# A change to a kernel

A Trainium2 kernel in Tile. Each change is traced through the code before it is run; then its result is given, and at the end why.

## The inputs

From the reference program:

~~~python
D_MODEL = 1024
BATCH = 1
SEQ = 512
DEPTH = 1
CONV_CH = D_MODEL // 2
CONV_WIDTH = 31
N_HEADS = 8
HEAD_DIM = 64
ATTN_WIDTH = N_HEADS * HEAD_DIM
D_FF = ((8 * D_MODEL // 3 + 255) // 256) * 256
Q_BLOCK = 128
EPS = 1e-6
COL_SIZES = (2 * CONV_CH,
             ATTN_WIDTH,
             ATTN_WIDTH,
             ATTN_WIDTH,
             N_HEADS,
             D_MODEL,
             D_MODEL)
IN_COLS = sum(COL_SIZES)
COL_SPLITS = tuple(int(s) for s in np.cumsum(COL_SIZES)[:-1])
kernel_name = "hybrid_conformer_conv_fox_attention_swiglu"
_drawn_inputs = setup_inputs
def setup_inputs(seed: int = 0) -> dict:
    key = jax.random.key(seed)
    ks = jax.random.split(key, 20)
    f32 = jnp.float32
    def nrm(k, shape, fan_in):
        return jax.random.normal(k, shape, f32) * fan_in ** -0.5
    def gain(k, shape):
        return 1.0 + 0.02 * jax.random.normal(k, shape, f32)
    return {
        "x": jax.random.normal(ks[0], (BATCH, SEQ, D_MODEL), f32),
        "g_mix": gain(ks[1], (DEPTH, D_MODEL)),
        "w_in": nrm(ks[2], (DEPTH, D_MODEL, IN_COLS), D_MODEL),
        "b_forget": jax.random.uniform(ks[3], (DEPTH, N_HEADS), f32, 2.0, 5.0),
        "w_dw": nrm(ks[4], (DEPTH, CONV_WIDTH, CONV_CH), CONV_WIDTH),
        "b_dw": 0.02 * jax.random.normal(ks[5], (DEPTH, CONV_CH), f32),
        "g_conv_ln": gain(ks[6], (DEPTH, CONV_CH)),
        "b_conv_ln": 0.02 * jax.random.normal(ks[7], (DEPTH, CONV_CH), f32),
        "w_conv_out": nrm(ks[8], (DEPTH, CONV_CH, D_MODEL), CONV_CH),
        "g_q": gain(ks[9], (DEPTH, HEAD_DIM)),
        "g_k": gain(ks[10], (DEPTH, HEAD_DIM)),
        "w_attn_out": nrm(ks[11], (DEPTH, ATTN_WIDTH, D_MODEL), ATTN_WIDTH),
        "w_out": nrm(ks[12], (DEPTH, D_MODEL, D_MODEL), D_MODEL),
        "g_ffn": gain(ks[13], (DEPTH, D_MODEL)),
        "w_ffn_in": nrm(ks[14], (DEPTH, D_MODEL, 2 * D_FF), D_MODEL),
        "w_ffn_out": nrm(ks[15], (DEPTH, D_FF, D_MODEL), D_FF),
    }
def setup_inputs(seed=0):
    import zlib
    import numpy as np
    out = dict(_drawn_inputs(seed))
    spreads = {}
    factors = {'g_mix': 5.522,
     'b_dw': 10.492,
     'g_conv_ln': 20.209,
     'b_conv_ln': 48.698,
     'g_q': 8.0,
     'g_k': 8.0,
     'g_ffn': 10.351}
    for name, (base, spread) in spreads.items():
        noise = np.random.default_rng([zlib.crc32(name.encode()), seed]).standard_normal(out[name].shape)
        drawn = base * np.exp(spread * noise) if base else spread * noise
        out[name] = __import__('jax').numpy.asarray(drawn.astype(out[name].dtype))
    for name, factor in factors.items():
        out[name] = (out[name] * factor).astype(out[name].dtype)
    return out
~~~

## The kernel

This version passes the check below. Parts that the changes do not touch are left out, as marked.

~~~python
from contextlib import ExitStack, contextmanager
import concourse.bass as bass
import concourse.tile as tile
from concourse import mybir
from concourse._compat import with_exitstack
from concourse.masks import make_causal_mask, make_identity, make_upper_triangular
F32 = mybir.dt.float32
F32R = mybir.dt.float32r
BF16 = mybir.dt.bfloat16
AF = mybir.ActivationFunctionType
ALU = mybir.AluOpType
AX = mybir.AxisListType
P = 128
S = 512
NT = S // P
D = 1024
KT = D // P
CC = 512
NJ = CC // P
CW = 31
H = 8
HD = 64
AW = H * HD
DFF = 2816
NF = DFF // P
EPS = 1e-6
NEG = -1e30
A1, A2, Q0, K0, V0, GA0, GB0 = 0, 512, 1024, 1536, 2048, 2568, 3592
@with_exitstack
def hybrid_layer(ctx, tc, x, g_mix, w_in, b_forget, w_dw, b_dw, g_ln, b_ln, w_conv_out,
                 g_q, g_k, w_attn_out, w_out, g_ffn, w_ffn_in, w_ffn_out, out):
    nc = tc.nc
    A, G = nc.scalar, nc.gpsimd
    x, out = x[0], out[0]
    w_in, w_conv_out, w_attn_out = w_in[0], w_conv_out[0], w_attn_out[0]
    w_out, w_ffn_in, w_ffn_out = w_out[0], w_ffn_in[0], w_ffn_out[0]
    keep = ctx.enter_context(tc.tile_pool(name="keep", bufs=1))
    wp = ctx.enter_context(tc.tile_pool(name="wp", bufs=2))
    big = ctx.enter_context(tc.tile_pool(name="big", bufs=1))
    sm = ctx.enter_context(tc.tile_pool(name="sm", bufs=4))
    ps = ctx.enter_context(tc.tile_pool(name="ps", bufs=4, space=bass.MemoryType.PSUM))
    side = tc.alloc_tile_pool(name="side", bufs=1, side="right", reuse_waits="tile")
    ctx.enter_context(tc.manual_schedule())
    def acc(n=512):
        return ps.tile([P, n], F32, tag="acc", name="acc")
    def mx(n=512):
        return ps.tile([P, n], F32, tag="mx", name="mx")
    def slot(dt=F32, name="s2"):
        return big.tile([P, 542], dt, tag="s2", bufs=26, name=name)
    def g8(dt=F32, name="g8"):
        return side.tile([P, 4, 512], dt, tag="g8", bufs=5, name=name)
    def x4(dt=F32, name="x4"):
        return big.tile([P, D], dt, tag="x4", bufs=4, name=name)
    def wk(dt=F32, name="wk"):
        return big.tile([P, 512], dt, tag="wk", bufs=4, name=name)
    def split(hi, lo, src):
        A.copy(hi, src)
        V.tensor_tensor(lo, src, hi.bitcast(F32), op=ALU.subtract)
    class Line:
        now = 0
        threads = []
# ... lines 62 to 65 left out
        def pe_adds(cls, ns):
            cls.pe += ns
            while cls.filler and cls.ve <= cls.pe - cls.margin:
                ve = cls.ve
                if next(cls.filler, True):
                    cls.filler = None
                cls.ve += min(ve - cls.pe, 0)
        @classmethod
        def ve_adds(cls, ns):
            cls.ve = max(cls.ve, cls.pe) + ns
        @classmethod
        def spawn(cls, gen, delay=0, order=0):
            th = [cls.now + delay, gen, order]
            cls.threads.append(th)
            return th
        @classmethod
        def step(cls, th):
            try:
                th[0] = cls.now + next(th[1])
            except StopIteration:
                cls.threads.remove(th)
        @classmethod
        def tick(cls):
            cls.now += 1
            for th in sorted(cls.threads, key=lambda th: th[2]):
                while th in cls.threads and th[0] <= cls.now:
                    cls.step(th)
        @classmethod
        def join(cls, *ths):
            for th in ths:
                while th in cls.threads:
                    cls.pe = max(cls.pe, cls.ve)
                    cls.step(th)
    class Clocked:
        def __init__(self, engine, adds):
            self.engine, self.adds = engine, adds
        def __getattr__(self, name):
            f = getattr(self.engine, name)
            def call(out, *args, **kw):
                n = 1
                for d in out.shape[1:]:
                    n *= d
                self.adds(name, n, args)
                return f(out, *args, **kw)
            return call
    def v_adds(name, n, args):
        if name in ("tensor_reduce", "bn_stats"):
            n = 512
        Line.ve_adds((66 + n * (8 if name == "reciprocal" else 1)) / 0.96 + 20)
    def t_adds(name, n, args):
        if name == "transpose":
            Line.pe_adds(56 if args[0].dtype == F32R else 107)
        else:
            Line.pe_adds(max(n / 2.4, 107) if args[0].dtype == F32R else n / 0.6)
    V, T = Clocked(nc.vector, v_adds), Clocked(nc.tensor, t_adds)
    plan = []
    def add_group(w, kt, nk, c0, n, pair=None):
        first = len(plan)
        for k0 in range(0, kt, nk):
            plan.append(dict(w=w, k0=k0, nk=nk, c0=c0, n=n, pair=pair))
        return range(first, len(plan))
    ga1 = [add_group(w_in, KT, 4, A1 + j * P, P, A2 + j * P) for j in range(2)]
    ga2 = add_group(w_in, KT, 2, A1 + 256, 256, A2 + 256)
    gq = add_group(w_in, KT, 2, Q0, 512)
# ... lines 130 to 132 left out
    gg = [add_group(w_in, KT, 2, (GA0, GB0)[wh] + g * 512, 512) for wh, g in order_g]
    gya = [add_group(w_attn_out, 4, 2, g * 512, 512) for g in range(2)]
    gyc = [add_group(w_conv_out, 4, 2, g * 512, 512) for g in range(2)]
    go = [add_group(w_out, KT, 2, c * 512, 512) for c in range(2)]
    RAW = 3
    by_dma = [*range(gq[0], gg[0][0]), *range(gg[1][0], gg[-1][-1] + 1)]
    loaded, ready = [], []
    def halves(d):
        return [(0, d["c0"])] + ([(d["n"], d["pair"])] if d["pair"] is not None else [])
    def w_rows(d, c0):
        rows = d["w"][d["k0"] * P:(d["k0"] + d["nk"]) * P, :].rearrange("(k p) c -> p k c", p=P)
        return rows[:, :, c0:c0 + d["n"]]
    def load(i):
        while len(loaded) <= min(i, len(plan) - 1):
            d = plan[len(loaded)]
            n = d["n"]
            cols = n * (1 if d["pair"] is None else 2)
            raw = wp.tile([P, d["nk"], cols], F32, tag="raw", bufs=RAW, name="wraw")
            for at, c0 in halves(d):
                nc.sync.dma_start(raw[:, :, at:at + n], w_rows(d, c0))
            loaded.append(raw)
    def prepare(i):
        while len(ready) <= min(i, len(plan) - 1):
# ... lines 156 to 158 left out
            hi = wp.tile(list(raw.shape), F32R, tag="whi", bufs=3, name="whi")
            lo = wp.tile(list(raw.shape), F32R, tag="wlo", bufs=3, name="wlo")
# ... lines 161 to 169 left out
    def chunk(i):
        prepare(i + 2)
        load(i + 2 + RAW)
        d = plan[i]
        return ready[i][0], ready[i][1], d["k0"], d["nk"]
    def mm3(o, l_hi, l_lo, r_hi, r_lo, first, last):
        T.matmul(o, l_hi, r_hi, start=first, stop=False)
        T.matmul(o, l_hi, r_lo, start=False, stop=False)
        T.matmul(o, l_lo, r_hi, start=False, stop=last)
    def t_block(o, ch, col, r_of, k_end, passes=(0, 1, 2), by_k=True):
        hi, lo, k0, nk = ch
        if by_k and passes == (0, 1, 2):
            order = [(kk, p) for kk in range(nk) for p in passes]
        else:
            order = [(kk, p) for p in passes for kk in range(nk)]
        for kk, p in order:
            T.matmul(o, (hi, hi, lo)[p][:, kk, col:col + P], r_of(k0 + kk)[p == 1],
                     start=k0 + kk == 0 and p == 0, stop=k0 + kk == k_end and p == 2)
    def t_group(group, cols, r_of, done, before=None):
        bank = [acc() for _ in cols]
        k_end = plan[group[-1]]["k0"] + plan[group[-1]]["nk"] - 1
        for i in group:
            ch = chunk(i)
            if before:
                before(i)
            for s, col in enumerate(cols):
                t_block(bank[s], ch, col, r_of, k_end)
                if i == group[-1]:
                    done(s, bank)
                Line.tick()
    def n_group(group, l_of, done, tail=1, accs=acc):
        n = plan[group[0]]["n"]
        bank = [accs(n) for _ in range(NT)]
        k_end = plan[group[-1]]["k0"] + plan[group[-1]]["nk"] - 1
        def one(ch, t):
            hi, lo, k0, nk = ch
            for kk in range(nk):
                l_hi, l_lo = l_of(k0 + kk, t)
                mm3(bank[t], l_hi, l_lo, hi[:, kk, :], lo[:, kk, :], k0 + kk == 0, k0 + kk == k_end)
        body, last = group[:len(group) - tail], group[len(group) - tail:]
        for i in body:
            ch = chunk(i)
            for t in range(NT):
                one(ch, t)
                Line.tick()
        prepare(last[0] + 2)
        load(last[0] + 2 + RAW)
        chs = [ready[i] + (plan[i]["k0"], plan[i]["nk"]) for i in last]
        todo = [(t, ch) for t in range(NT) for ch in chs]
        for t, ch in todo:
            one(ch, t)
            if t == NT - 1 and (tail == 1 or ch is not chs[-1]):
                prepare(last[0] + 3 + [c is ch for c in chs].index(True))
            if ch is chs[-1]:
                done(t, bank[t])
            Line.tick()
    def gain_row(g, queue):
        rows = [slot(name="grow")[0:1, :512] for _ in range(2)]
        for c, r_ in enumerate(rows):
            queue.dma_start(r_, g[:, c * 512:(c + 1) * 512])
        return rows
    def gain_bcast(row, bank):
        res = []
        for c in range(2):
            b_ = bank()
            T.matmul(b_, onesr.bitcast(F32)[0:1, :], row[c], start=True, stop=True)
            res.append(b_)
        return res
    row = gain_row(g_mix, nc.sync)
    onesr = keep.tile([P, P], F32R, name="onesr")
    V.memset(onesr.bitcast(F32), 1.0)
    ident = keep.tile([P, P], F32, name="ident")
    make_identity(nc, ident)
    nhalf = keep.tile([P, 32], F32, name="nhalf")
    V.memset(nhalf, -0.5)
    xt = [x4(name=f"x{t}") for t in range(NT)]
    def load_x(t):
        for c in (0, 512):
            nc.sync.dma_start(xt[t][:, c:c + 512], x[t * P:(t + 1) * P, c:c + 512])
# ... lines 249 to 255 left out
    hT_hi = side.tile([P, KT, S], F32R, name="hT_hi")
    hT_lo = side.tile([P, KT, S], F32R, name="hT_lo")
    def rstd(ss, scale, n=1):
        ms = sm.tile([P, n], F32, tag=f"ms{n}", bufs=4 if n == 1 else 2, name="ms")
        V.tensor_scalar(ms, ss, scale, EPS, op0=ALU.mult, op1=ALU.add)
        return power(ms, n)
    def power(ms, n=1):
        r = sm.tile([P, n], F32, tag=f"rs{n}", bufs=4 if n == 1 else 2, name="rs")
        G.tensor_tensor(r, ms, nhalf[:, :n], op=ALU.pow)
        return r
    def half(tl, c):
        return tl[:, c * 512:c * 512 + 512]
    def mean_sq(dst, tl, c):
        junk = wk(BF16, name="junk")
        A.activation(junk, half(tl, c), AF.Square, scale=D ** -0.5, accum_out=dst[:, c:c + 1])
    def rstd2(ms2):
        ms = sm.tile([P, 1], F32, tag="ms1", name="ms")
        V.scalar_tensor_tensor(ms, ms2[:, 0:1], EPS, ms2[:, 1:2], op0=ALU.add, op1=ALU.add)
        return power(ms)
    def x_stats(t):
        ms2 = sm.tile([P, 2], F32, tag="ms2", name="ms2")
        for c in range(2):
            mean_sq(ms2, xt[t], c)
        return rstd2(ms2)
    def transpose4(src):
        pt = mx()
        for k in range(4):
            T.transpose(pt[:, k * P:(k + 1) * P], src[:, k * P:(k + 1) * P], ident)
        return pt
    def to_hT(t, c, pt, hi, lo):
        split(hi[:, c * 4:c * 4 + 4, t * P:(t + 1) * P], lo[:, c * 4:c * 4 + 4, t * P:(t + 1) * P],
              pt.rearrange("p (k c) -> p k c", c=P))
    def x_scale(t, c, inv):
        V.scalar_tensor_tensor(half(xt[t], c), half(xt[t], c), inv, g_ps[c], op0=ALU.mult, op1=ALU.mult)
    def x_rest(t):
        for c in range(2):
            x_scale(t, c, inv[t])
        yield 3
        for c in range(2):
            to_hT(t, c, transpose4(half(xt[t], c)), hT_hi, hT_lo)
    apad = [None] * NJ
    def conv_in(j, p1, p2, c0=0, n=S):
        sg = wk(name="sg")
        A.activation(sg[:, :n], p2, AF.Sigmoid)
        V.tensor_tensor(apad[j][:, 30 + c0:30 + c0 + n], p1, sg[:, :n], op=ALU.mult)
    for j in range(NJ):
        apad[j] = slot(name=f"apad{j}")
        G.memset(apad[j][:, :30], 0.0)
    def first_pairs(groups, r_hi, r_lo, late, done, early=None):
        (a0, a1), (b0, b1) = groups
        def ahead(i):
            prepare(i)
            load(i + RAW)
        ahead(a0)
        banks = {}
# ... lines 311 to 336 left out
    inv = [x_stats(0), None, None, None]
    x_scale(0, 0, inv[0])
    pt0 = [transpose4(half(xt[0], 0))]
    inv[1] = x_stats(1)
# ... lines 341 to 349 left out
    def x_second():
        pt = transpose4(half(xt[1], 1))
        prepare(1)
        ms2 = sm.tile([P, 2], F32, tag="ms2", name="ms2")
        mean_sq(ms2, xt[2], 0)
        to_hT(1, 1, pt, hT_hi, hT_lo)
        mean_sq(ms2, xt[2], 1)
        inv[2] = rstd2(ms2)
        inv[3] = x_stats(3)
# ... lines 359 to 361 left out
    identr = side.tile([P, P], F32R, name="identr")
    A.copy(identr, ident)
    prm_n = big.tile([34, CC], F32, tag="wk", bufs=4, name="prm_n")
# ... lines 365 to 368 left out
    gqk = side.tile([P, 2, HD], F32, name="gqk")
    G.dma_start(gqk[:, 0, :], g_q.broadcast_to([P, HD]))
    G.dma_start(gqk[:, 1, :], g_k.broadcast_to([P, HD]))
    bf = side.tile([P, H], F32, name="bf")
    G.dma_start(bf, b_forget.broadcast_to([P, H]))
    tri = big.tile([P, P], F32, tag="wk", bufs=4, name="tri")
    make_upper_triangular(nc, tri, 1.0, diag=True)
    mask = side.tile([P, S], F32, name="mask")
    G.memset(mask, 0.0)
    make_causal_mask(nc, mask[:, 384:512], NEG)
    trir = side.tile([P, P], F32R, name="trir")
    prm = side.tile([P, NJ, 34], F32, name="prm")
# ... lines 381 to 390 left out
    def conv():
        for js in ((0, 1), (2, 3)):
            for tap in range(CW):
                for j in js:
                    yield False
                    if tap == 0:
                        V.tensor_scalar(cv[j][:, :S], apad[j][:, 0:S], prm[:, j, 0:1], prm[:, j, CW:CW + 1],
                                        op0=ALU.mult, op1=ALU.add)
                    else:
                        V.scalar_tensor_tensor(cv[j][:, :S], apad[j][:, tap:tap + S], prm[:, j, tap:tap + 1],
                                               cv[j][:, :S], op0=ALU.mult, op1=ALU.add)
    Line.filler = conv()
    def conv_done(s, bank):
        if s % 2:
            conv_in(2 + s // 2, bank[s - 1], bank[s])
    t_group(ga2, [0, 256, 128, 384], h_r, conv_done)
    def qk_done(dst):
        def done(t, b):
            A.copy(dst[:, t, :], b)
        return done
    def qk_norm(dst, gain):
        ssh = sm.tile([P, NT * H], F32, tag="ssh", bufs=2, name="ssh")
# ... lines 413 to 417 left out
        inv = rstd(ssh, 1.0 / HD, NT * H)
# ... lines 419 to 433 left out
    fz = side.tile([P, NT, H], F32, name="fz")
    def v_done(g):
        def done(t, b):
            raw = wk(name="v")
            n = 256 + H * g
            A.copy(raw[:, :n], b[:, :n])
            if g == 1:
                V.tensor_tensor(fz[:, t, :], raw[:, 256:256 + H], bf, op=ALU.add)
            src = raw[:, :256].rearrange("p (q b d) -> p q b d", b=2, d=HD)
            for odd in range(2):
                A.copy(v4(t, g)[:, :, odd, odd, :], src[:, :, odd, :])
            for odd in range(2):
                G.tensor_tensor(v4(t, g)[:, :, odd, 1 - odd, :], src[:, :, odd, :],
                                v4(t, g)[:, :, odd, odd, :].bitcast(F32), op=ALU.subtract)
        return done
    c_q = side.tile([P, NT, H, 2], F32R, name="c_q")
    c_k = side.tile([P, NT, H, 2], F32R, name="c_k")
# ... lines 451 to 453 left out
        az, e, t1, t2, sr, lf, pre, c_n = (part(scr, i) for i in range(8))
        V.tensor_scalar(az, fz, -1.0, None, op0=ALU.mult)
        V.tensor_tensor(az, az, fz, op=ALU.max)
        A.activation(e, az, AF.Exp, scale=-1.0)
        yield 2
        V.tensor_scalar(az, fz, 0.0, None, op0=ALU.min)
        V.tensor_scalar(t1, e, 2.0, None, op0=ALU.add)
        V.reciprocal(t1, t1)
        V.tensor_tensor(t1, t1, e, op=ALU.mult)
        V.tensor_tensor(t2, t1, t1, op=ALU.mult)
# ... lines 464 to 466 left out
        V.scalar_tensor_tensor(sr, sr, 1.0, t1, op0=ALU.add, op1=ALU.mult)
# ... lines 468 to 477 left out
        T.matmul(co, trir, fl2(lf_hi), start=True, stop=False)
        T.matmul(co, trir, fl2(lf_lo), start=False, stop=False)
        T.matmul(co, onesr, fl2(pr_hi), start=False, stop=False)
        T.matmul(co, onesr, fl2(pr_lo), start=False, stop=True)
# ... lines 482 to 488 left out
    for i in range(2):
        a_ = side.tile([P, NT, 196], F32R, name=f"sq{i}")
        b_ = side.tile([P, NT, 132], F32R, name=f"sk{i}")
# ... lines 492 to 495 left out
    OT = [None] * 4
    def h_split(h):
        hs = slice(h * HD, (h + 1) * HD)
        sq, sk = sq_t[h % 2], sk_t[h % 2]
        A.copy(sk[:, :, 64:128], kn[:, :, hs])
        A.copy(sq[:, :, 0:64], qn[:, :, hs])
        A.copy(sq[:, :, 64:128], sq[:, :, 0:64].bitcast(F32))
        G.tensor_tensor(sk[:, :, 0:64], kn[:, :, hs], sk[:, :, 64:128].bitcast(F32), op=ALU.subtract)
        G.tensor_tensor(sq[:, :, 128:192], qn[:, :, hs], sq[:, :, 0:64].bitcast(F32), op=ALU.subtract)
    def h_aug(h):
        G.tensor_copy(sq_t[h % 2][:, :, 192:194], c_q[:, :, h, :].bitcast(F32))
        G.tensor_copy(sk_t[h % 2][:, :, 130:132], c_k[:, :, h, :].bitcast(F32))
    def h_tr(src, c0, n, copy):
        pt = mx()
        for t in range(NT):
            T.transpose(pt[:n, t * P:(t + 1) * P].bitcast(F32R), src[:, t, c0:c0 + n], identr)
        o = slot(F32R, "qkt")
        copy(o[:n, :S], pt[:n, :])
        return o
    where = {0: (0, 0), 1: (1, 0), 2: (2, 0), 3: (2, 256)}
    def h_scores(ops):
        k1, q1, k2, q2 = ops
        banks = {3: mx(), 2: mx(), 1: mx()}
        banks[0] = banks[2]
# ... lines 520 to 530 left out
        for i in (3, 2, 1, 0):
            n = (i + 1) * P
            pr = wk(name="p")
            nm = sm.tile([P, 1], F32, tag="nm", name="nm")
            V.tensor_tensor_reduce(pr[:, :n], sp[i], mask[:, 512 - n:], -1.0, 3.0e38,
                                   op0=ALU.add, op1=ALU.min, accum_out=nm)
            rsum = sm.tile([P, 1], F32, tag="rsum", name="rsum")
# ... lines 538 to 540 left out
        for i in (3, 2, 1, 0):
            n = (i + 1) * P
            rinv = sm.tile([P, 1], F32, tag="rinv", name="rinv")
# ... lines 544 to 547 left out
        banks = {}
# ... lines 549 to 559 left out
    def h_out(h, banks):
        pv = mx()
        todo = [(kb, 0) for kb in range(NT)] + [(kb, 1) for kb in reversed(range(NT))]
# ... lines 563 to 569 left out
        if h % 2 == 0:
            OT[h // 2] = big.tile([P, 2, S], F32R, tag="x4", bufs=4, name="OT")
        rs = slice((h % 2) * HD, (h % 2 + 1) * HD)
        rl = slice((1 - h % 2) * HD, (2 - h % 2) * HD)
        o_ = wk(name="o")
# ... lines 575 to 578 left out
    def h_operands(h):
        sq, sk = sq_t[h % 2], sk_t[h % 2]
        k1 = h_tr(sk, 0, 128, A.copy)
        q1 = h_tr(sq, 0, 128, V.tensor_copy)
        yield 1
        k2 = h_tr(sk, 64, 68, A.copy)
        q2 = h_tr(sq, 128, 68, A.copy)
        if h + 1 < H:
            h_split(h + 1)
            h_aug(h + 1)
        return k1, q1, k2, q2
    def attention():
        while any(th in Line.threads for th in (qn_th, kn_th, fg_th)):
# ... lines 592 to 612 left out
    for (wh, g), grp in zip(order_g, gg):
# ... lines 614 to 616 left out
    aT = []
    def gate_sigmoid(wh):
        for g in range(2):
            for s in range(4):
                A.activation(gate[wh, g][:, s, :], gate[wh, g][:, s, :], AF.Sigmoid)
                yield s % 2
    def conv_norm():
        lnt = []
        def normalise(t):
            pt, mv, r = lnt[t]
            ln = slot(name="ln")[:, :S]
            V.tensor_scalar(ln, pt, mv[:, 0:1], r, op0=ALU.subtract, op1=ALU.mult)
            lnt[t] = ln
        for t in range(NT):
# ... lines 631 to 633 left out
            st = sm.tile([P, 6], F32, tag="bst", name="bst")
            V.bn_stats(st, pt)
            mv = sm.tile([P, 2], F32, tag="mv", name="mv")
# ... lines 637 to 654 left out
    Line.filler = None
    sig_th = Line.spawn(gate_sigmoid(1))
    def ya_done(g):
        def done(s, bank):
            V.tensor_tensor(gate[1, g][:, s, :], bank[s], gate[1, g][:, s, :], op=ALU.mult)
        return done
    merged, m_ths = [], []
    def m_split(g, s, hi, lo):
        A.copy(hi[:, :S], gate[0, g][:, s, :])
        yield 1 + g
        V.tensor_tensor(lo[:, :S], gate[0, g][:, s, :], hi[:, :S].bitcast(F32), op=ALU.subtract)
    def yc_done(g):
        def done(s, bank):
            V.tensor_tensor(gate[0, g][:, s, :], bank[s], gate[0, g][:, s, :], op=ALU.mult)
            (V if g else G).tensor_tensor(gate[0, g][:, s, :], gate[0, g][:, s, :], gate[1, g][:, s, :], op=ALU.add)
            hi, lo = slot(F32R, "mhi"), slot(F32R, "mlo")
            merged.append((hi, lo))
            m_ths.append(Line.spawn(m_split(g, s, hi, lo), 1 - g))
        return done
# ... lines 674 to 684 left out
    x1 = []
# ... lines 686 to 689 left out
    g_bc2 = []
    ms2 = [sm.tile([P, 2], F32, tag="ms2", name="ms2") for _ in range(NT)]
    norm_th = [None] * NT
    def o_done(c):
        def done(t, b):
            V.tensor_tensor(half(x1[t], c), half(x1[t], c), b, op=ALU.add)
            mean_sq(ms2[t], x1[t], c)
            if c == 0 and t == 2:
                Line.spawn(gain2(), 4)
            if c == 1:
                norm_th[t] = Line.spawn(norm2(t), 1, order=-t)
        return done
    def gain2():
        for b_ in gain_bcast(row, mx):
            g_bc2.append(slot(name="gffn")[:, :S])
            A.copy(g_bc2[-1], b_)
        yield 0
# ... lines 707 to 710 left out
    side = tc.alloc_tile_pool(name="ffn", bufs=1, side="right", reuse_waits="tile")
    KH = KT // 2
    def rw8(shape, dt=F32, name="rw8"):
        return side.tile(shape, dt, tag="rw8", bufs=4, name=name)
    raws = {}
    def ffn_load(f):
        raw = rw8([P, 2, KT, P], name="wf")
        for u in range(2):
            c0 = u * DFF + f * P
            nc.sync.dma_start(raw[:, u], w_ffn_in[:, c0:c0 + P].rearrange("(k p) c -> p k c", p=P))
        raws[f] = raw
    bop = {q: [side.tile([P, KH, 256], F32R, name=f"b{q}{w}") for w in "hl"] for q in range(7)}
    B11, B21, B22, T1, T2, T3, T4 = range(7)
    hr = [rw8([P, 2, KH, 256], name="hr") for _ in range(2)]
    ffn_load(0)
    ffn_load(1)
    def norm2(t):
        inv = rstd2(ms2[t])
        yield 1
        hh = [wk(name="h2"), wk(name="h2")]
        for c in range(2):
            V.scalar_tensor_tensor(hh[c], half(x1[t], c), inv, g_bc2[c], op0=ALU.mult, op1=ALU.mult)
        th, pos = divmod(t, 2)
        cs = slice(pos * P, pos * P + P)
        for c in range(2):
            yield 2
            pt = transpose4(hh[c]).rearrange("p (k c) -> p k c", c=P)
            q = {(0, 0): B11, (1, 0): B21, (1, 1): B22}.get((c, th))
            if q is None:
                A.copy(hr[th][:, c, :, cs], pt)
            else:
                hi, lo = bop[q]
                split(hi[:, :, cs], lo[:, :, cs], pt)
                A.copy(hr[th][:, c, :, cs], pt)
        if th:
            b11, b21, b12, b22 = (hr[w][:, c, :, cs] for w, c in ((0, 0), (0, 1), (1, 0), (1, 1)))
            t1, t2, t3, t4 = (slot(name="tq")[:, :S].rearrange("p (k c) -> p k c", c=P) for _ in range(4))
            V.tensor_tensor(t1, b12, b11, op=ALU.subtract)
            V.tensor_tensor(t2, b22, t1, op=ALU.subtract)
            G.tensor_tensor(t3, b22, b12, op=ALU.subtract)
            for q, tq in ((T2, t2), (T1, t1)):
                split(bop[q][0][:, :, cs], bop[q][1][:, :, cs], tq)
            V.tensor_tensor(t4, b21, t2, op=ALU.subtract)
            yield 1
            for q, tq in ((T3, t3), (T4, t4)):
                split(bop[q][0][:, :, cs], bop[q][1][:, :, cs], tq)
    seq = [(f, p) for p in (1, 2) for f in (0, 1)]
    for a in range(0, NF, 2):
        nxt = [a + 2, a + 3] if a + 2 < NF else []
        for p, fs in ((6, (a, a + 1)), (5, (a, a + 1)), (7, (a, a + 1)), (1, nxt), (4, (a, a + 1)),
                      (3, (a, a + 1)), (2, nxt)):
            seq += [(f, p) for f in fs]
    B_OF = {1: B11, 2: B21, 3: B22, 4: T4, 5: T1, 6: T2, 7: T3}
    NS = len(seq)
    sums, ops_ = {}, {}
    def quarter(f, r, c):
        return raws[f][:, r, c * KH:(c + 1) * KH, :]
    def first_sum(f):
        sums[f, 5] = s1 = slot(name="ws")[:, :S].rearrange("p (k c) -> p k c", c=P)
        G.tensor_tensor(s1, quarter(f, 1, 0), quarter(f, 1, 1), op=ALU.add)
    def w_sum(n):
        f, p = seq[n]
        tmp = lambda: slot(name="ws")[:, :S].rearrange("p (k c) -> p k c", c=P)
        if p == 4 and f + 2 < NF:
            first_sum(f + 2)
        elif p == 6:
            sums[f, 6] = s2 = tmp()
            V.tensor_tensor(s2, sums[f, 5], quarter(f, 0, 0), op=ALU.subtract)
        elif p == 5:
            sums[f, 7] = s3 = quarter(f, 1, 0)
            G.tensor_tensor(s3, quarter(f, 0, 0), s3, op=ALU.subtract)
        elif p == 7:
            sums[f, 3] = s4 = quarter(f, 0, 1)
            V.tensor_tensor(s4, s4, sums[f, 6], op=ALU.subtract)
    def w_src(f, p):
        return {1: lambda: quarter(f, 0, 0), 2: lambda: quarter(f, 0, 1), 4: lambda: quarter(f, 1, 1)}.get(
            p, lambda: sums[f, p])()
    op_n = [0]
    def w_hi(n):
        f, p = seq[n]
        if n < 4:
            o = [slot(F32R, "wo")[:, :S].rearrange("p (k c) -> p k c", c=P) for _ in range(2)]
        else:
            tag = ("raw", "whi", "wlo")[op_n[0] % 3]
            op_n[0] += 1
            o_ = wp.tile([P, 2, KH, P], F32R, tag=tag, bufs=3, name="wo")
            o = [o_[:, 0], o_[:, 1]]
        ops_[n] = o
        A.copy(o[0], w_src(f, p))
    def w_lo(n):
        f, p = seq[n]
        hi, lo = ops_[n]
        (G if p in (3, 7) else V).tensor_tensor(lo, w_src(f, p), hi.bitcast(F32), op=ALU.subtract)
        if p == 3 and f + 4 < NF:
            ffn_load(f + 4)
    act = [None] * NF
    X, Y, Z, ct = {}, {}, {}, {}
    def product(n):
        f, p = seq[n]
        hi, lo = ops_.pop(n)
        bh, bl = bop[B_OF[p]]
        if p == 1:
            X[f] = acc(256)
        elif p == 2:
            Z[f] = mx(256)
        elif p == 5:
            Y[f] = mx(256)
        o = Z[f] if p == 2 else Y[f] if p in (3, 5) else X[f]
        for w in range(3):
            for k in range(KH):
                T.matmul(o, (hi, hi, lo)[w][:, k, :], (bh, bl, bh)[w][:, k, :],
                         start=p in (1, 2, 5) and w + k == 0, stop=w == 2 and k == KH - 1,
                         skip_group_check=p not in (1, 2, 5))
    def pair_tile(key, f):
        if f % 2 == 0:
            ct[key] = wk(name="ct")
        return ct[key][:, (f % 2) * 256:(f % 2) * 256 + 256]
    c11, c12, c22 = {}, {}, {}
    def combine(n):
        f, p = seq[n]
        if p == 1:
            c11[f] = pair_tile("c11", f)
            A.copy(c11[f], X[f])
        elif p == 2:
            V.tensor_tensor(c11[f], Z[f], c11[f], op=ALU.add)
            A.activation(c11[f], c11[f], AF.Silu)
        elif p == 6:
            c12[f] = pair_tile("c12", f)
            A.copy(c12[f], X[f])
        elif p == 7:
            c22[f] = pair_tile("c22", f)
            A.copy(c22[f], X[f])
            V.tensor_tensor(c22[f], Y[f], c22[f], op=ALU.add)
        elif p == 4:
            act[f] = slot(name="act")[:, :S]
            V.tensor_tensor(act[f][:, :256], c11[f], X[f], op=ALU.mult)
        elif p == 3:
            V.tensor_tensor(c12[f], Y[f], c12[f], op=ALU.add)
            A.activation(c12[f], c12[f], AF.Silu)
            G.tensor_tensor(act[f][:, 256:], c12[f], c22[f], op=ALU.mult)
    done_ = dict(s=0, h=0, l=0)
    LEAD = dict(s=10, h=6, l=5)
    def prep_to(n):
        for key, fn in (("s", w_sum), ("h", w_hi), ("l", w_lo)):
            while done_[key] <= min(n + LEAD[key], NS - 1) and (n >= 4 or seq[done_[key]][0] < 2):
                fn(done_[key])
                done_[key] += 1
    def prep_first():
        yield 0
        for n in range(4):
            if n < 2:
                first_sum(n)
            w_hi(n)
            w_lo(n)
            yield 2
        done_.update(s=4, h=4, l=4)
    down, acts = {}, {}
    def down_load(k):
        raw = wp.tile([P, D], F32, tag="raw", bufs=3, name="wd")
        nc.sync.dma_start(raw, w_ffn_out[k * P:(k + 1) * P, :])
        down[k] = [raw]
    def down_split(k):
        raw, = down[k]
        hi = wp.tile([P, D], F32R, tag="whi", bufs=3, name="wdh")
        lo = wp.tile([P, D], F32R, tag="wlo", bufs=3, name="wdl")
        split(hi, lo, raw)
        down[k] = hi, lo
    def act_split(k):
        a_ = rw8([P, 2, S], F32R, name="a2")
        split(a_[:, 0], a_[:, 1], act[k])
        acts[k] = a_
    first_ths = Line.spawn(prep_first(), 2)
    n_group(go[1], m_l, o_done(1), tail=3)
    Line.join(first_ths, norm_th[0], norm_th[1])
    for n in range(NS):
        if n == 4:
            Line.join(norm_th[2], norm_th[3])
            ffn_load(2)
            ffn_load(3)
        prep_to(n)
        if n >= NS - 4:
            i = n - NS + 4
            if i < 2:
                down_load(i)
            else:
                down_split(i - 2)
                act_split(i - 2)
        product(n)
        combine(n)
        if n < 4:
            Line.tick()
            Line.tick()
    banks = [(acc, acc, mx, mx)[i % 4]() for i in range(8)]
    for k in range(NF):
        for i in range(k + 1, min(k + 3, NF)):
            if i not in down:
                down_load(i)
        if k + 1 < NF and len(down[k + 1]) == 1:
            down_split(k + 1)
            act_split(k + 1)
        hi, lo = down[k]
        for i in range(8):
            t, c = divmod(i, 2)
            ts, cs = slice(t * P, (t + 1) * P), slice(c * 512, (c + 1) * 512)
            mm3(banks[i], acts[k][:, 0, ts], acts[k][:, 1, ts], hi[:, cs], lo[:, cs], k == 0, k == NF - 1)
            if k == NF - 1:
                V.tensor_tensor(x1[t][:, cs], x1[t][:, cs], banks[i], op=ALU.add)
                nc.sync.dma_start(out[t * P:(t + 1) * P, cs], x1[t][:, cs])
    side.release()
_INS = ["x", "g_mix", "w_in", "b_forget", "w_dw", "b_dw", "g_conv_ln", "b_conv_ln", "w_conv_out",
        "g_q", "g_k", "w_attn_out", "w_out", "g_ffn", "w_ffn_in", "w_ffn_out"]
_OUTS = [((1, 512, 1024), "float32")]
def kernel(**inputs):
# ... lines 924 to 927 left out
    arrays, args = {}, []
    for name in _INS:
        a = _np.ascontiguousarray(inputs[name])
        arrays[f"in_{name}_dram"] = a
        args.append(nc.dram_tensor(f"in_{name}_dram", a.shape, mybir.dt.from_np(a.dtype), kind="ExternalInput").ap())
    for i, (shape, dtype) in enumerate(_OUTS):
        dt = mybir.dt.from_np(_np.dtype(dtype))
        args.append(nc.dram_tensor(f"out_{i}_dram", shape, dt, kind="ExternalOutput").ap())
# ... lines 936 to 940 left out
~~~

## The check

Each version is built for the chip and then run in the instruction-level simulator with its race detector on. The run must end, and the outputs must be finite and agree with the reference within bounds. A version can fail by a data race, a semaphore race, a deadlock, NaN or inf, wrong values, a read of memory that it has not written, or a refusal by the build. The simulator fills memory that was never written with NaN and refuses most reads of bytes that still belong to an earlier tile. Tile gives a tile its slot at its first write; tiles of one tag take their slots in the order in which the code first writes them, while other ready work may be reordered; a deadlock over slots is found when the kernel is built.

## Change 1, to the kernel above

~~~diff
--- before.py
+++ after.py
@@ -135,7 +135,7 @@
     gyc = [add_group(w_conv_out, 4, 2, g * 512, 512) for g in range(2)]
     go = [add_group(w_out, KT, 2, c * 512, 512) for c in range(2)]
     RAW = 3
-    by_dma = [*range(gq[0], gg[0][0]), *range(gg[1][0], gg[-1][-1] + 1)]
+    by_dma = range(ga2[0], len(plan))
     loaded, ready = [], []
     def halves(d):
         return [(0, d["c0"])] + ([(d["n"], d["pair"])] if d["pair"] is not None else [])
@@ -710,209 +710,260 @@
     side.release()
     side = tc.alloc_tile_pool(name="ffn", bufs=1, side="right", reuse_waits="tile")
     KH = KT // 2
-    def rw8(shape, dt=F32, name="rw8"):
-        return side.tile(shape, dt, tag="rw8", bufs=4, name=name)
-    raws = {}
-    def ffn_load(f):
-        raw = rw8([P, 2, KT, P], name="wf")
-        for u in range(2):
-            c0 = u * DFF + f * P
-            nc.sync.dma_start(raw[:, u], w_ffn_in[:, c0:c0 + P].rearrange("(k p) c -> p k c", p=P))
-        raws[f] = raw
-    bop = {q: [side.tile([P, KH, 256], F32R, name=f"b{q}{w}") for w in "hl"] for q in range(7)}
+    NP = NF // 2
+    def f4(dt=F32, name="f4"):
+        return side.tile([P, KH, 256], dt, tag="f4", bufs=22, name=name)
+    op_n = [0]
+    def wp4(dt=F32R, name="wo"):
+        tag = ("raw", "whi", "wlo")[op_n[0] % 3]
+        op_n[0] += 1
+        return wp.tile([P, KH, 256], dt, tag=tag, bufs=3, name=name)
+    def raw4(dt=F32R, name="wo"):
+        return wp.tile([P, KH, 256], dt, tag="raw", bufs=3, name=name)
+    def w_quarter(m, u, c):
+        c0 = u * DFF + m * 256
+        return w_ffn_in[c * 512:(c + 1) * 512, c0:c0 + 256].rearrange("(k p) c -> p k c", p=P)
+    WHERE = {"A11": (0, 0), "A12": (0, 1), "A21": (1, 0), "A22": (1, 1)}
+    wq = {}
+    def f_load(m, key):
+        if m >= NP:
+            return
+        wq[m, key] = t = f4(name="w" + key)
+        nc.sync.dma_start(t, w_quarter(m, *WHERE["A21" if key == "S1" else key]))
+        if key == "S1":
+            G.dma_start(t, w_quarter(m, 1, 1), accum_op=ALU.add)
+    def f_sum(m, key):
+        a, b, = {"S2": ("S1", "A11"), "S3": ("A11", "A21"), "S4": ("A12", "A11")}[key]
+        o = {"S2": "A11", "S3": "A21", "S4": "A12"}[key]
+        V.tensor_tensor(wq[m, o], wq[m, a], wq[m, b], op=ALU.subtract)
+    SRC = {1: "A11", 2: "A12", 3: "A12", 4: "A22", 5: "S1", 6: "A11", 7: "A21"}
+    ops_ = {}
+    def w_neg(m, p, alloc=wp4):
+        lo = alloc(F32R, "wl")
+        ops_[m, p] = [None, lo]
+        A.activation(lo, wq[m, SRC[p]], AF.Copy, scale=-1.0)
+        G.dma_start(lo, w_quarter(m, *WHERE[SRC[p]]), accum_op=ALU.add)
+    def w_hi(m, p, alloc=wp4):
+        hi = alloc(F32R, "wh")
+        A.copy(hi, wq[m, SRC[p]])
+        ops_.setdefault((m, p), [None, None])[0] = hi
+    def w_lo(m, p, alloc=wp4):
+        hi, lo = ops_[m, p][0], alloc(F32R, "wl")
+        ops_[m, p][1] = lo
+        V.tensor_tensor(lo, wq[m, SRC[p]], hi.bitcast(F32), op=ALU.subtract)
+    seq = [(0, 1), (0, 2), (1, 1), (1, 2),
+           (0, 5), (0, 6), (1, 5), (0, 7), (1, 6), (0, 4), (1, 7), (0, 3), (2, 1), (1, 4), (2, 2), (1, 3)]
+    for m in range(2, NP):
+        seq += [s_ for s_ in ((m, 5), (m, 6), (m + 1, 1), (m, 7), (m + 1, 2), (m, 4), (m, 3)) if s_[0] < NP]
+    at = {s_: n for n, s_ in enumerate(seq)}
+    NS = len(seq)
+    todo = [[] for _ in range(NS)]
+    def plan_for(m, p, lead, fn, *args):
+        if (m, p) in at:
+            todo[max(at[m, p] - lead, 0)].append((fn, args))
     B11, B21, B22, T1, T2, T3, T4 = range(7)
-    hr = [rw8([P, 2, KH, 256], name="hr") for _ in range(2)]
-    ffn_load(0)
-    ffn_load(1)
+    B_OF = {1: B11, 2: B21, 3: B22, 4: T4, 5: T1, 6: T2, 7: T3}
+    bop = {}
+    def b_op(q):
+        if q not in bop:
+            bop[q] = f4(F32R, "bh"), f4(F32R, "bl")
+        return bop[q]
+    for key in ("A11", "A12", "S1", "A21", "A22"):
+        f_load(0, key)
+        if key[:2] == "A1":
+            f_load(1, key)
+    def k4(t):
+        return t[:, :S].rearrange("p (k c) -> p k c", c=P)
+    h_raw = {}
     def norm2(t):
         inv = rstd2(ms2[t])
         yield 1
         hh = [wk(name="h2"), wk(name="h2")]
-        for c in range(2):
-            V.scalar_tensor_tensor(hh[c], half(x1[t], c), inv, g_bc2[c], op0=ALU.mult, op1=ALU.mult)
         th, pos = divmod(t, 2)
         cs = slice(pos * P, pos * P + P)
-        for c in range(2):
-            yield 2
-            pt = transpose4(hh[c]).rearrange("p (k c) -> p k c", c=P)
-            q = {(0, 0): B11, (1, 0): B21, (1, 1): B22}.get((c, th))
-            if q is None:
-                A.copy(hr[th][:, c, :, cs], pt)
-            else:
-                hi, lo = bop[q]
-                split(hi[:, :, cs], lo[:, :, cs], pt)
-                A.copy(hr[th][:, c, :, cs], pt)
-        if th:
-            b11, b21, b12, b22 = (hr[w][:, c, :, cs] for w, c in ((0, 0), (0, 1), (1, 0), (1, 1)))
-            t1, t2, t3, t4 = (slot(name="tq")[:, :S].rearrange("p (k c) -> p k c", c=P) for _ in range(4))
-            V.tensor_tensor(t1, b12, b11, op=ALU.subtract)
-            V.tensor_tensor(t2, b22, t1, op=ALU.subtract)
-            G.tensor_tensor(t3, b22, b12, op=ALU.subtract)
-            for q, tq in ((T2, t2), (T1, t1)):
-                split(bop[q][0][:, :, cs], bop[q][1][:, :, cs], tq)
-            V.tensor_tensor(t4, b21, t2, op=ALU.subtract)
-            yield 1
-            for q, tq in ((T3, t3), (T4, t4)):
-                split(bop[q][0][:, :, cs], bop[q][1][:, :, cs], tq)
-    seq = [(f, p) for p in (1, 2) for f in (0, 1)]
-    for a in range(0, NF, 2):
-        nxt = [a + 2, a + 3] if a + 2 < NF else []
-        for p, fs in ((6, (a, a + 1)), (5, (a, a + 1)), (7, (a, a + 1)), (1, nxt), (4, (a, a + 1)),
-                      (3, (a, a + 1)), (2, nxt)):
-            seq += [(f, p) for f in fs]
-    B_OF = {1: B11, 2: B21, 3: B22, 4: T4, 5: T1, 6: T2, 7: T3}
-    NS = len(seq)
-    sums, ops_ = {}, {}
-    def quarter(f, r, c):
-        return raws[f][:, r, c * KH:(c + 1) * KH, :]
-    def first_sum(f):
-        sums[f, 5] = s1 = slot(name="ws")[:, :S].rearrange("p (k c) -> p k c", c=P)
-        G.tensor_tensor(s1, quarter(f, 1, 0), quarter(f, 1, 1), op=ALU.add)
-    def w_sum(n):
-        f, p = seq[n]
-        tmp = lambda: slot(name="ws")[:, :S].rearrange("p (k c) -> p k c", c=P)
-        if p == 4 and f + 2 < NF:
-            first_sum(f + 2)
+        def scale(c):
+            V.scalar_tensor_tensor(hh[c], half(x1[t], c), inv, g_bc2[c], op0=ALU.mult, op1=ALU.mult)
+        def turn(c):
+            pt = transpose4(hh[c])
+            h_raw[t, c] = k4(slot(name="hr"))
+            A.copy(h_raw[t, c], k4(pt))
+        def t_split(q, src):
+            split(b_op(q)[0][:, :, cs], b_op(q)[1][:, :, cs], src)
+        def sub(o, a, b):
+            V.tensor_tensor(o, a, b, op=ALU.subtract)
+        scale(0)
+        scale(1)
+        if th == 0:
+            for c, q in ((0, B11), (1, B21)):
+                yield 2
+                turn(c)
+                t_split(q, h_raw[t, c])
+            return
+        yield 1000
+        turn(0)
+        t1 = h_raw[t - 2, 0]
+        sub(t1, h_raw[t, 0], t1)
+        t_split(T1, t1)
+        yield 1000
+        turn(1)
+        yield 1000
+        b22 = h_raw[t, 1]
+        t2, t3, t4 = k4(slot(name="t2")), h_raw[t, 0], h_raw[t - 2, 1]
+        sub(t2, b22, t1)
+        t_split(T2, t2)
+        yield 1000
+        sub(t3, b22, t3)
+        t_split(T3, t3)
+        yield 1000
+        sub(t4, t4, t2)
+        t_split(T4, t4)
+        yield 1000
+        t_split(B22, b22)
+    act = [None] * NF
+    X, Y, Z = {}, {}, {}
+    def product(m, p):
+        hi, lo = ops_.pop((m, p))
+        bh, bl = bop[B_OF[p]]
+        new = p in (1, 2, 5)
+        if p == 1:
+            X[m] = acc()
+        elif p == 2:
+            Z[m] = mx()
+        elif p == 5:
+            Y[m] = mx()
+        o = Z[m] if p == 2 else Y[m] if p in (3, 5) else X[m]
+        for f in range(2):
+            fs = slice(f * P, f * P + P)
+            for w in range(3):
+                for k in range(KH):
+                    first = new and f + w + k == 0
+                    T.matmul(o[:, f * 256:f * 256 + 256], (hi, hi, lo)[w][:, k, fs], (bh, bl, bh)[w][:, k, :],
+                             start=first, stop=w == 2 and k == KH - 1, skip_group_check=not (new and f == 0))
+    c11, c12, c22 = {}, {}, {}
+    def combine(m, p):
+        if p == 1:
+            c11[m] = wk(name="c11")
+            A.copy(c11[m], X[m])
+        elif p == 2:
+            V.tensor_tensor(c11[m], Z[m], c11[m], op=ALU.add)
+            A.activation(c11[m], c11[m], AF.Silu)
         elif p == 6:
-            sums[f, 6] = s2 = tmp()
-            V.tensor_tensor(s2, sums[f, 5], quarter(f, 0, 0), op=ALU.subtract)
-        elif p == 5:
-            sums[f, 7] = s3 = quarter(f, 1, 0)
-            G.tensor_tensor(s3, quarter(f, 0, 0), s3, op=ALU.subtract)
+            c12[m] = wk(name="c12")
+            A.copy(c12[m], X[m])
         elif p == 7:
-            sums[f, 3] = s4 = quarter(f, 0, 1)
-            V.tensor_tensor(s4, s4, sums[f, 6], op=ALU.subtract)
-    def w_src(f, p):
-        return {1: lambda: quarter(f, 0, 0), 2: lambda: quarter(f, 0, 1), 4: lambda: quarter(f, 1, 1)}.get(
-            p, lambda: sums[f, p])()
-    op_n = [0]
-    def w_hi(n):
-        f, p = seq[n]
-        if n < 4:
-            o = [slot(F32R, "wo")[:, :S].rearrange("p (k c) -> p k c", c=P) for _ in range(2)]
-        else:
-            tag = ("raw", "whi", "wlo")[op_n[0] % 3]
-            op_n[0] += 1
-            o_ = wp.tile([P, 2, KH, P], F32R, tag=tag, bufs=3, name="wo")
-            o = [o_[:, 0], o_[:, 1]]
-        ops_[n] = o
-        A.copy(o[0], w_src(f, p))
-    def w_lo(n):
-        f, p = seq[n]
-        hi, lo = ops_[n]
-        (G if p in (3, 7) else V).tensor_tensor(lo, w_src(f, p), hi.bitcast(F32), op=ALU.subtract)
-        if p == 3 and f + 4 < NF:
-            ffn_load(f + 4)
-    act = [None] * NF
-    X, Y, Z, ct = {}, {}, {}, {}
-    def product(n):
-        f, p = seq[n]
-        hi, lo = ops_.pop(n)
-        bh, bl = bop[B_OF[p]]
-        if p == 1:
-            X[f] = acc(256)
-        elif p == 2:
-            Z[f] = mx(256)
-        elif p == 5:
-            Y[f] = mx(256)
-        o = Z[f] if p == 2 else Y[f] if p in (3, 5) else X[f]
-        for w in range(3):
-            for k in range(KH):
-                T.matmul(o, (hi, hi, lo)[w][:, k, :], (bh, bl, bh)[w][:, k, :],
-                         start=p in (1, 2, 5) and w + k == 0, stop=w == 2 and k == KH - 1,
-                         skip_group_check=p not in (1, 2, 5))
-    def pair_tile(key, f):
-        if f % 2 == 0:
-            ct[key] = wk(name="ct")
-        return ct[key][:, (f % 2) * 256:(f % 2) * 256 + 256]
-    c11, c12, c22 = {}, {}, {}
-    def combine(n):
-        f, p = seq[n]
-        if p == 1:
-            c11[f] = pair_tile("c11", f)
-            A.copy(c11[f], X[f])
-        elif p == 2:
-            V.tensor_tensor(c11[f], Z[f], c11[f], op=ALU.add)
-            A.activation(c11[f], c11[f], AF.Silu)
-        elif p == 6:
-            c12[f] = pair_tile("c12", f)
-            A.copy(c12[f], X[f])
-        elif p == 7:
-            c22[f] = pair_tile("c22", f)
-            A.copy(c22[f], X[f])
-            V.tensor_tensor(c22[f], Y[f], c22[f], op=ALU.add)
+            c22[m] = slot(name="c22")[:, :S]
+            A.copy(c22[m], X[m])
+            V.tensor_tensor(c22[m], Y[m], c22[m], op=ALU.add)
         elif p == 4:
-            act[f] = slot(name="act")[:, :S]
-            V.tensor_tensor(act[f][:, :256], c11[f], X[f], op=ALU.mult)
+            for i in range(2):
+                act[2 * m + i] = slot(name="act")[:, :S]
+                hs = slice(i * 256, i * 256 + 256)
+                V.tensor_tensor(act[2 * m + i][:, :256], c11[m][:, hs], X[m][:, hs], op=ALU.mult)
         elif p == 3:
-            V.tensor_tensor(c12[f], Y[f], c12[f], op=ALU.add)
-            A.activation(c12[f], c12[f], AF.Silu)
-            G.tensor_tensor(act[f][:, 256:], c12[f], c22[f], op=ALU.mult)
-    done_ = dict(s=0, h=0, l=0)
-    LEAD = dict(s=10, h=6, l=5)
-    def prep_to(n):
-        for key, fn in (("s", w_sum), ("h", w_hi), ("l", w_lo)):
-            while done_[key] <= min(n + LEAD[key], NS - 1) and (n >= 4 or seq[done_[key]][0] < 2):
-                fn(done_[key])
-                done_[key] += 1
+            V.tensor_tensor(c12[m], Y[m], c12[m], op=ALU.add)
+            A.activation(c12[m], c12[m], AF.Silu)
+            for i in range(2):
+                hs = slice(i * 256, i * 256 + 256)
+                V.tensor_tensor(act[2 * m + i][:, 256:], c12[m][:, hs], c22[m][:, hs], op=ALU.mult)
     def prep_first():
         yield 0
-        for n in range(4):
-            if n < 2:
-                first_sum(n)
-            w_hi(n)
-            w_lo(n)
-            yield 2
-        done_.update(s=4, h=4, l=4)
+        w_neg(0, 1, raw4), w_hi(0, 1, raw4)
+        yield 2
+        w_neg(0, 2, f4), w_hi(0, 2, f4)
+        yield 2
+        w_neg(1, 1, f4), w_hi(1, 1, f4)
+        f_sum(0, "S3")
+        yield 2
+        f_sum(0, "S2")
+        w_neg(1, 2, f4), w_hi(1, 2, f4)
+        yield 1
+        f_sum(0, "S4")
+        w_hi(0, 5, raw4), w_lo(0, 5, f4)
+        yield 1
+        f_load(1, "S1")
+        f_load(1, "A21")
+    def one(n):
+        product(*seq[n])
+        combine(*seq[n])
     down, acts = {}, {}
+    def d_rows(k):
+        return w_ffn_out[k * P:(k + 1) * P, :]
     def down_load(k):
-        raw = wp.tile([P, D], F32, tag="raw", bufs=3, name="wd")
-        nc.sync.dma_start(raw, w_ffn_out[k * P:(k + 1) * P, :])
-        down[k] = [raw]
+        if k < NF:
+            raw = wp.tile([P, D], F32, tag="raw", bufs=3, name="wd")
+            nc.sync.dma_start(raw, d_rows(k))
+            down[k] = raw
     def down_split(k):
-        raw, = down[k]
-        hi = wp.tile([P, D], F32R, tag="whi", bufs=3, name="wdh")
-        lo = wp.tile([P, D], F32R, tag="wlo", bufs=3, name="wdl")
-        split(hi, lo, raw)
-        down[k] = hi, lo
+        if k < NF:
+            raw = down[k]
+            hi = wp.tile([P, D], F32R, tag="whi", bufs=3, name="wdh")
+            lo = wp.tile([P, D], F32R, tag="wlo", bufs=3, name="wdl")
+            A.activation(lo, raw, AF.Copy, scale=-1.0)
+            G.dma_start(lo, d_rows(k), accum_op=ALU.add)
+            A.copy(hi, raw)
+            down[k] = hi, lo
     def act_split(k):
-        a_ = rw8([P, 2, S], F32R, name="a2")
-        split(a_[:, 0], a_[:, 1], act[k])
-        acts[k] = a_
-    first_ths = Line.spawn(prep_first(), 2)
+        if k < NF:
+            hi, lo = f4(F32R, "ah"), f4(F32R, "al")
+            hi, lo = (t.rearrange("p k c -> p (k c)")[:, :S] for t in (hi, lo))
+            split(hi, lo, act[k])
+            acts[k] = hi, lo
+    for m in range(NP):
+        if m > 1:
+            for p in (1, 2):
+                plan_for(m, p, 5, w_neg, m, p)
+                plan_for(m, p, 2, w_hi, m, p)
+        plan_for(m, 4, 5, w_neg, m, 4)
+        plan_for(m, 4, 2, w_hi, m, 4)
+        if m > 0:
+            plan_for(m, 5, 4, f_sum, m, "S3")
+            plan_for(m, 5, 3, f_sum, m, "S2")
+            plan_for(m, 5, 3, f_sum, m, "S4")
+        for p in (5, 6, 7, 3):
+            if (m, p) != (0, 5):
+                plan_for(m, p, 2, w_hi, m, p)
+                plan_for(m, p, 2, w_lo, m, p)
+    after = {}
+    for m in range(NP):
+        after[m, 5] = (m + 1, "A21" if m else "A22")
+        after[m, 6] = (m + 2, "A11") if m + 2 < NP else (m + 1, "A22")
+        after[m, 7 if m else 4] = (m + 2, "A12")
+        if 0 < m < NP - 2:
+            after[m, 4] = (m + 1, "A22")
+        after[m, 3] = (m + 2, "S1")
+    first_th = Line.spawn(prep_first(), 1)
     n_group(go[1], m_l, o_done(1), tail=3)
-    Line.join(first_ths, norm_th[0], norm_th[1])
+    Line.join(first_th, norm_th[0], norm_th[1])
+    n2, n3 = (lambda: Line.step(norm_th[2])), (lambda: Line.step(norm_th[3]))
+    tokens = {0: (n2,), 1: (n2,), 2: (n3, n3, n2), 3: (n3, n2), 4: (n3, n2), 5: (n3,), 6: (n3, n2), 7: (n3,)}
     for n in range(NS):
-        if n == 4:
-            Line.join(norm_th[2], norm_th[3])
-            ffn_load(2)
-            ffn_load(3)
-        prep_to(n)
+        for th in tokens.get(n, ()):
+            if th is n2 and norm_th[2] in Line.threads or th is n3 and norm_th[3] in Line.threads:
+                th()
+        for fn, args in todo[n]:
+            fn(*args)
+        if n + 2 < NS and seq[n + 2] in after:
+            f_load(*after[seq[n + 2]])
+        one(n)
         if n >= NS - 4:
             i = n - NS + 4
-            if i < 2:
+            if i < 3:
                 down_load(i)
-            else:
-                down_split(i - 2)
+            if i > 0:
+                down_split(i - 1)
+            if i > 1:
                 act_split(i - 2)
-        product(n)
-        combine(n)
-        if n < 4:
-            Line.tick()
-            Line.tick()
     banks = [(acc, acc, mx, mx)[i % 4]() for i in range(8)]
     for k in range(NF):
-        for i in range(k + 1, min(k + 3, NF)):
-            if i not in down:
-                down_load(i)
-        if k + 1 < NF and len(down[k + 1]) == 1:
-            down_split(k + 1)
-            act_split(k + 1)
+        down_load(k + 3)
+        if k > 0:
+            down_split(k + 2)
+        act_split(k + 2)
         hi, lo = down[k]
         for i in range(8):
             t, c = divmod(i, 2)
             ts, cs = slice(t * P, (t + 1) * P), slice(c * 512, (c + 1) * 512)
-            mm3(banks[i], acts[k][:, 0, ts], acts[k][:, 1, ts], hi[:, cs], lo[:, cs], k == 0, k == NF - 1)
+            mm3(banks[i], acts[k][0][:, ts], acts[k][1][:, ts], hi[:, cs], lo[:, cs], k == 0, k == NF - 1)
             if k == NF - 1:
                 V.tensor_tensor(x1[t][:, cs], x1[t][:, cs], banks[i], op=ALU.add)
                 nc.sync.dma_start(out[t * P:(t + 1) * P, cs], x1[t][:, cs])
~~~

### Trace

1. The diff, hunk by hunk.
- `by_dma` becomes `range(ga2[0], len(plan))`, so `ga2` and `gg[0]` also take the DMA branch of `prepare`.
- `rw8` and `bop` (right-hand pool) become `f4`, 22 tiles of [P,4,256].
- `wp4` and `raw4` take `raw`/`whi`/`wlo`. `w_neg` forms lo as -hi plus an accumulating DMA from DRAM.
- `seq` works on column pairs m=0..10; `plan_for`, `todo` and `after` set when each sum, split and load is issued.
- `norm2` for t=2,3 is stepped by `tokens`. It keeps `h_raw` in `s2` slots.
- `product` fills a whole 512-column bank in two halves; `combine` uses `wk` and `s2`.
- Down stage: `down_load`, `down_split` and `act_split` run further ahead.

2. Space. `f4` is 4·256·4 = 4096 bytes, times 22 = 90112. The old tiles were 4·8192 + 14·4096 = 90112. The pool does not grow. `wo` in `wp` is 4096 bytes, the same as a [P,1024] raw.

3. `by_dma`. `prepare` is partly left out. `ga2` carries a pair, and whether the hidden branch walks `halves(d)` cannot be seen. The printed lines hold nothing against it.

4. Are the in-place sums ordered? S3 = A11-A21 goes into A21, S2 = S1-A11 into A11, S4 = A12-S2 into A12. `prep_first` issues S3(0) after hi(0,1), then S2(0), then S4(0) after hi(0,2). For m=1, S3 is at n=2, S2 and S4 at n=3, with hi(1,1) and hi(1,2) in `prep_first`. For m=2 ((2,5) at n=16): hi(2,1) n=10, hi(2,2) n=12, S3 n=12, S2 then S4 n=13. For m=10 ((10,5) at 72): S3 68, S2/S4 69, hi(10,1) 65, hi(10,2) 67. Originals are read before each overwrite.

5. Are loads issued before their reads? A22(1) is loaded at n=2, read at 8. A11(2): 3, read at 7. A21(2): 4, read at 12. A12(2): 7, read at 9. S1(2): 9, read at 13. A22(2): 11, read at 16. For m=10: A11 at 57 (read 62), S1 at 62 (read 69), A22 at 64 through `after[9, 6]` (read 70). `after[9, 4]` is not set, so nothing loads twice. S1 is a sync DMA followed by a gpsimd accumulate on the same tile; the Trainium skill's DMA page says such a pair needs the first one's completion semaphore, and Tile generates that wait from the tile's write-after-write. The same page allows accumulate and cast only from GpSimd, and these are on `G`.

6. Tokens. After `n_group`, norm2(2) has run its scales and stands at the first `yield 1000` (done at tick 13, scales at tick 14). norm2(3) stands at `yield 1`. Thread 2 needs 6 steps and gets n=0,1,2,3,4,6; thread 3 needs 7 and gets 2,2,3,4,5,6,7. T1 is whole at n=2 (used at 4), T2 at 4 (used at 5), T3 at 5 (used at 7), T4 at 6 (used at 9), B22 at 7 (used at 11). Every operand half is written in time. The algebra holds: t1=b12-b11, t2=b22-t1, t3=b22-b12, t4=b21-t2.

7. Can `f4` run out? Before the loop: 9 loads, 7 from `prep_first`, 4 for B11/B21 = 20. S1(0) has had its last reader, so 19 are live. n=0: T1, 21. Product (0,2) at n=1 frees two, 19. n=2: T2 and A22(1), 22; (1,1) frees two, 20. n=3: T3, 22; w_lo(0,6) frees A11(0), A11(2) takes it; (1,2) frees two, 20. n=4: T4, 22; S1(1) freed, A21(2) in; (0,5) frees its lo, 21. n=5: A21(0) freed, 20. n=6: B22, 22; A11(1) freed, A11(3) in. From then each load follows a release at the same n: n=7 A22(0) for A12(2), n=9 A12(0) for S1(2), n=14 S1(2) for A21(3), n=20 A12(2) for S1(4). The count reaches 22 and never passes it.

8. Can the `wp` rotation deadlock? Op 0 is hi(0,6) on `raw` at n=3. Through n=16 no tag passes three. At n=17, w_lo(2,7) is op 31 on `whi`, where lo(3,1), hi(2,6) and lo(2,4) are live: a fourth tile. Does the release depend on the blocked instruction? The first release is product (2,6) at n=17 on TensorE. Its operands were issued at n=15 and its bank X[2] was last read by the copy at n=12. VectorE waits, TensorE does not wait on it, so no cycle. The next period repeats this at n=24 on `raw`, again released by that n's product. It costs a wait only.

9. `raw4` during `go[1]`: at tick 1 two raws are taken; chunks 1 and 2 are already prepared. The third comes at tick 8, after `prepare(last[0] + 2)`. It closes.

10. `wk` (4 slots): c11[0] n=0, hh of t=3 n=2, c11[1] n=2, c12[0] n=5, c12[1] n=8. hh is read out by n=3, leaving four at n=8; c11[0] goes at n=9, c12[0] at n=11, c11[2] comes at n=12. Slots come from the free pool, so this fits. `s2` peaks near 23 late: 22 act tiles and c22.

11. PSUM. A [P,512] fp32 bank is 2 KiB. Only the first matmul of p=1,2,5 has `start`. The Trainium skill's PSUM page says it clears the bits of the whole bank, so the second half's first write overwrites. Later products add after `combine` has read X or Y. c12 takes X after M6, c22 after M7 plus Y before M3, act uses X after M4: right. Y is `mx`, at most two plus one Z.

12. Tail. n=73 loads 0; 74 loads 1, splits 0; 75 loads 2, splits 1, act 0; 76 splits 2, act 1. In the down loop at k=1, split 3 finds `whi` holding 1 and 2. Each `down[k]` and `acts[k]` exists before its `mm3`. At n=74 a raw load may wait for product 75, whose operands are already issued.

13. Weighing. No fault follows from the printed lines. The riskiest new access is w_lo(2,7) into a full `whi`, closed by `product(*seq[n])` for (2,6), which needs nothing later. The unseen `prepare` branch for the paired `ga2` remains a smaller doubt. The forecast is that the version should pass.

Verdict before the run: it passes the check (chance of passing: 77 in 100).

### Result

The version passed the check.

## Why change 1 passed

A near version deadlocked:

~~~text
DeadlockException: Deadlock detected!
Tile whi_3557 (needed by I-3559, InstTensorCopy from kernel.py::161) is waiting for a slot of tag 'whi' (without tag= or offset=, a tile's tag is its name) of pool 'wp' (bufs=3); all of that tag's slots are held by wh_3524, whi_3446, whi_3484.
If the tiles on a line above must be live at the same time, raise bufs= for their tag or give some of them another tag.
  line 990, in kernel: with tile.TileContext(nc) as tc:
~~~

From that version to this one (the hunks that bear on the fault; 5 others are left out):

~~~diff
--- before.py
+++ after.py
@@ -719,4 +719,6 @@
         op_n[0] += 1
         return wp.tile([P, KH, 256], dt, tag=tag, bufs=3, name=name)
+    def raw4(dt=F32R, name="wo"):
+        return wp.tile([P, KH, 256], dt, tag="raw", bufs=3, name=name)
     def w_quarter(m, u, c):
         c0 = u * DFF + m * 256
@@ -872,5 +868,5 @@
     def prep_first():
         yield 0
-        w_neg(0, 1), w_hi(0, 1)
+        w_neg(0, 1, raw4), w_hi(0, 1, raw4)
         yield 2
         w_neg(0, 2, f4), w_hi(0, 2, f4)
~~~

The place where it most easily breaks is the `wp` pool while `go[1]` still runs. `go[1]` has 8/2 = 4 chunks. With `tail=3` the last three are used together for every `t`, so all three `whi` slots are needed until the group ends.

In the near version, `w_neg(0, 1), w_hi(0, 1)` used the default `wp4`: op 0 took `raw`, op 1 took `whi`. `prep_first` writes them at tick 1. `prepare(last[0] + 2)`, after tick 4, then asks for the fourth chunk's `whi`. The message shows just that: `whi_3557` waits while `wh_3524`, `whi_3446` and `whi_3484` hold the tag. `wh_3524` is very likely hi(0,1), and the two others chunks 1 and 2 (the writer's line lies in the left-out part of `prepare`). hi(0,1) is freed by product (0,1), which needs B11 and so the results of `go[1]`: a cycle.

`w_neg(0, 1, raw4), w_hi(0, 1, raw4)` puts both early tiles on `raw`, where at tick 1 only chunk 3's raw is still live: 2 + 1 = 3. The third, hi(0,5), comes at tick 8.

The old kernel took its first four operands from `slot`, outside `wp`. The deciding rule, slots held until the last reader, comes from the code and the message.

On a chip. No chip run of this version is shown, and a pass in the simulator leaves that open.

The trace in hindsight. The forecast was right. Step 9 came closest to the deciding point: it closed the `raw` count during `go[1]`, but did not count `whi`, where three tail chunks leave no slot; step 8's count starts only at n=3.

Step 1 is incomplete in "so `ga2` and `gg[0]` also take the DMA branch": `range(ga2[0], len(plan))` also takes in `gya`, `gyc` and `go`, which are 4 + 4 + 8 = 16 further chunks. Step 3 inherits that and rested on the left-out lines of `prepare`; the pass settles its doubt over the paired `ga2` for the simulator. Step 12's wait of a raw load at n=74 for product 75 does not arise: `raw` then holds only hi(10,4) and load 0 beside load 1, three tiles. Recounting steps 2 and 4 to 12 found no other error.

To carry over. When a change lets a later phase take tiles early from a rotating set of tags, count per tag the tiles that the phase still running must hold together, here the three `whi` of a `tail=3` group, and check whether the early tile's release depends on that phase.
